# A change to a kernel

A Trainium2 kernel in Tile. Each change is traced through the code before it is run; then its result is given, and at the end why.

## The inputs

From the reference program:

~~~python
D_MODEL = 1024
BATCH = 1
SEQ = 1024
DEPTH = 1
DEC_BATCH = 8
DEC_SEQ = 8
PAST_LEN = 8192
PAGE_SIZE = 128
EPS = 1e-6
POOL_WINDOWS = (2, 4, 8, 16)
N_POOL_GROUPS = len(POOL_WINDOWS)
D_POOL = D_MODEL // 2
POOL_GROUP = D_POOL // N_POOL_GROUPS
POOL_BUF = max(POOL_WINDOWS) - 1
SSM_EXPAND = 2
D_INNER = SSM_EXPAND * D_MODEL
HEAD_DIM = 64
N_HEADS = D_INNER // HEAD_DIM
N_BC_GROUPS = 4
HEADS_PER_GROUP = N_HEADS // N_BC_GROUPS
D_STATE = 128
CONV_W = 4
D_XBC = D_INNER + 2 * N_BC_GROUPS * D_STATE
CHUNK = 128
N_BRANCH = 2
SPLITS = (D_POOL, 2 * D_POOL, 2 * D_POOL + D_INNER, 2 * D_POOL + D_INNER + D_XBC,
          2 * D_POOL + D_INNER + D_XBC + N_HEADS)
IN_COLS = 2 * D_POOL + D_INNER + D_XBC + N_HEADS + N_BRANCH * D_MODEL
kernel_name = "pool_ssd_gated_hybrid_step"
_drawn_inputs = setup_inputs
def setup_inputs(seed: int = 0) -> dict:
    key = jax.random.key(seed)
    ks = jax.random.split(key, 24)
    nrm = lambda k, shape, s: jax.random.normal(k, shape, jnp.float32) * s
    dt0 = jnp.exp(jax.random.uniform(ks[13], (DEPTH, N_HEADS), jnp.float32, np.log(1e-3), np.log(1e-1)))
    return {
        "x_prompt": nrm(ks[0], (BATCH, SEQ, D_MODEL), 1.0),
        "x_sample": nrm(ks[1], (DEC_BATCH, DEC_SEQ, D_MODEL), 1.0),
        "state_pool": nrm(ks[2], (DEPTH, DEC_BATCH, POOL_BUF, D_POOL), 1.0),
        "state_conv": nrm(ks[3], (DEPTH, DEC_BATCH, CONV_W - 1, D_XBC), 1.0),
        "state_ssm": nrm(ks[4], (DEPTH, DEC_BATCH, N_HEADS, HEAD_DIM, D_STATE), 0.5),
        "c_prompt": nrm(ks[5], (BATCH, D_MODEL), 1.0),
        "c_sample": nrm(ks[6], (DEC_BATCH, D_MODEL), 1.0),
        "w_ada": nrm(ks[7], (DEPTH, D_MODEL, 3 * D_MODEL), 0.5 * D_MODEL ** -0.5),
        "b_ada": nrm(ks[8], (DEPTH, 3 * D_MODEL), 0.02),
        "norm_g": 1.0 + nrm(ks[9], (DEPTH, D_MODEL), 0.05),
        "w_in": nrm(ks[10], (DEPTH, D_MODEL, IN_COLS), D_MODEL ** -0.5),
        "conv_w": nrm(ks[11], (DEPTH, CONV_W, D_XBC), CONV_W ** -0.5),
        "conv_b": nrm(ks[12], (DEPTH, D_XBC), 0.02),
        "dt_bias": dt0 + jnp.log(-jnp.expm1(-dt0)),
        "a_log": jnp.log(jax.random.uniform(ks[14], (DEPTH, N_HEADS), jnp.float32, 1.0, 16.0)),
        "d_skip": 1.0 + nrm(ks[15], (DEPTH, N_HEADS), 0.1),
        "ssm_norm_g": 1.0 + nrm(ks[16], (DEPTH, D_INNER), 0.05),
        "pool_w": nrm(ks[17], (DEPTH, N_POOL_GROUPS, POOL_GROUP, POOL_GROUP), POOL_GROUP ** -0.5),
        "pool_scale": 1.0 + nrm(ks[18], (DEPTH, D_POOL), 0.1),
        "w_pool_out": nrm(ks[19], (DEPTH, D_POOL, D_MODEL), D_POOL ** -0.5),
        "w_ssm_out": nrm(ks[20], (DEPTH, D_INNER, D_MODEL), D_INNER ** -0.5),
        "w_o": nrm(ks[21], (DEPTH, D_MODEL, D_MODEL), D_MODEL ** -0.5),
        "final_g": 1.0 + nrm(ks[22], (D_MODEL,), 0.05),
    }
def setup_inputs(seed=0):
    import zlib
    import numpy as np
    out = dict(_drawn_inputs(seed))
    spreads = {}
    factors = {'d_skip': 8.0, 'ssm_norm_g': 7.011, 'pool_scale': 5.987}
    for name, (base, spread) in spreads.items():
        noise = np.random.default_rng([zlib.crc32(name.encode()), seed]).standard_normal(out[name].shape)
        drawn = base * np.exp(spread * noise) if base else spread * noise
        out[name] = __import__('jax').numpy.asarray(drawn.astype(out[name].dtype))
    for name, factor in factors.items():
        out[name] = (out[name] * factor).astype(out[name].dtype)
    return out
~~~

## The kernel

This version passes the check below. Parts that the changes do not touch are left out, as marked.

~~~python
from contextlib import ExitStack
import concourse.bass as bass
import concourse.tile as tile
from concourse import mybir
from concourse.masks import make_identity
from concourse._compat import with_exitstack
F32 = mybir.dt.float32
F32R = mybir.dt.float32r
AF = mybir.ActivationFunctionType
ALU = mybir.AluOpType
PSUM = bass.MemoryType.PSUM
DRAM = bass.MemoryType.DRAM
PRI = 0
PRIO = 2000
PW = (1,)
RAW = 3
# ... lines 17 to 24 left out
P = 128
D = 1024
KT = D // P
SEQ = 1024
NB = 8
NS = 64
T = SEQ + NS
DI = 2048
NH = 32
# ... lines 34 to 36 left out
CH = 128
NC = SEQ // CH
EPS = 1e-6
C_UP, C_ZP, C_Z, C_X, C_DT, C_G = 0, 512, 1024, 3072, 6144, 6176
# ... lines 41 to 44 left out
HF, SB = T // 2, T // 4
# ... lines 46 to 53 left out
):
    nc = tc.nc
    uid = [0]
    def nm(s):
        uid[0] += 1
        return f"{s}_{uid[0]}"
    cp = ctx.enter_context(tc.tile_pool(name="cp", bufs=1))
    wp = ctx.enter_context(tc.tile_pool(name="wp", bufs=3))
    sm = ctx.enter_context(tc.tile_pool(name="sm", bufs=2))
# ... lines 63 to 66 left out
    def open_(name, bufs, side="left"):
        cm = tc.tile_pool(name=name, bufs=bufs, side=side, reuse_waits="tile")
# ... lines 69 to 71 left out
        for _ in range(n):
# ... lines 73 to 75 left out
    pa = open_("pa", 1)
    right = tc.tile_pool(name="tf", bufs=1, side="right", reuse_waits="tile")
# ... lines 78 to 82 left out
    def PB():
        return psB.tile([P, 512], F32, tag="ps", name=nm("ps"))
    def PA():
        return psA.tile([P, 512], F32, tag="mm", name=nm("mm"))
    def const(shape, name, dt=F32):
        return cp.tile(shape, dt, tag=name, name=name)
    load = nc.sync.dma_start
    store_ = nc.scalar.dma_start
    mm = nc.tensor.matmul
    act = nc.scalar.activation
    V = nc.vector
    ident = const([P, P], "ident")
# ... lines 95 to 97 left out
    nc.gpsimd.affine_select(blk, blk, [[-8, NB]], ALU.is_ge, 0.0, base=0, channel_multiplier=1)
    nc.gpsimd.affine_select(blk, blk, [[8, NB]], ALU.is_ge, 0.0, base=7, channel_multiplier=-1)
    ones = const([P, P], "ones")
    nc.gpsimd.memset(ones, 1.0)
    eps = const([P, 1], "eps")
    nc.gpsimd.memset(eps, EPS)
    rc = const([P, 15], "rc")
    for t in range(15):
        nc.gpsimd.memset(rc[:, t:t + 1], 1.0 / (t + 1))
# ... lines 107 to 113 stand in the diff
    store_(vb[40:44, :], pool_scale[0].rearrange("(m p) -> m p", p=P))
    act(c9, c9, AF.Silu)
    scT = const([P, KT, 32], "scT")
    nc.gpsimd.memset(scT, 0.0)
    ps = PB()
    for k in range(KT):
        nc.tensor.transpose(ps[:, k * 9:k * 9 + 9], c9[:, k * P:(k + 1) * P], ident[:9, :9])
    V.tensor_copy(scT[:, :, 0:9], ps[:, :72].rearrange("p (k b) -> p k b", b=9))
    vT = const([P, 44], "vT")
    ps = PB()
    nc.tensor.transpose(ps[:, :44], vb, ident[:44, :44])
    V.tensor_copy(vT, ps[:, :44])
    V.tensor_scalar(vT[:, 8:16], vT[:, 8:16], 1.0, None, ALU.add)
    pscl = vT[:, 40:44]
    def split(raw, ncols=P):
        hi = wp.tile([P, 4, P], F32R, tag="whi", name=nm("whi"), bufs=4)
        lo = wp.tile([P, 4, P], F32R, tag="wlo", name=nm("wlo"), bufs=4)
        act(hi[:, :, :ncols], raw[:, :, :ncols], AF.Copy)
        nc.gpsimd.tensor_tensor(lo[:, :, :ncols], raw[:, :, :ncols], hi[:, :, :ncols].bitcast(F32), ALU.subtract)
# ... lines 133 to 145 stand in the diff
    def wcols(c0):
        return lambda: prep(w_in[0, :, c0:c0 + P], KT)
    xr = []
    ss = const([P, 9], "ss")
    rs = const([P, 9], "rs")
    hh_ = [None] * KT
    hl_ = [None] * KT
    def x_load(i):
        n = P if i < 8 else NS
        xt = HS([P, D])
# ... lines 156 to 160 left out
            sqj = pa.tile([P, D], F32, tag="rawA", name=nm("sqj"), bufs=3)
# ... lines 162 to 180 left out
        for half in range(2):
# ... lines 182 to 185 left out
    def x0_turn(k, after=None):
# ... lines 187 to 199 left out
        for half in range(2):
# ... lines 201 to 211 left out
    for half in range(2):
        mr = pa.tile([P, 256], F32, tag="rawA", name=nm("mr"), bufs=3)
        act(mr, pm[half][:, :256], AF.Copy)
        ps = PB()
# ... lines 216 to 224 left out
    def h_group(g3):
# ... lines 226 to 231 left out
        for k in range(KT):
            t = tf[k][:, o:o + w]
            if g3 == 0:
                hh_[k] = H()
                src = t
            else:
                src = x_turn(g3, k)
            hi = hh_[k][:, o:o + w]
            sc, sh = md[:, 8 + k], md[:, k]
            direct = g3 == 0 and k < DIR
# ... lines 242 to 248 stand in the diff
                                sc[:, 1:9].unsqueeze(2).to_broadcast([P, NB, 8]), ALU.mult)
                V.tensor_tensor(ts_, ts_, sh[:, 1:9].unsqueeze(2).to_broadcast([P, NB, 8]), ALU.add)
            if not direct:
                ins = act(hi, t, AF.Copy)
            if g3 == 0:
                h_ins.append(ins)
# ... lines 255 to 263 left out
    def gemm(w, rh, rl, nk, done, blocks=GB):
        for _ in gemm_(w, rh, rl, nk, done, blocks):
            pass
    def gemm_(w, rh, rl, nk, done, blocks=GB):
        for o, n in blocks:
            ps = PA()
            for k in range(nk):
                hi, lo = w[k // 4]
                a, b = hi[:, k % 4, :], lo[:, k % 4, :]
                mm(ps[:, :n], a, rh[k][:, o:o + n], start=(k == 0), stop=False)
                mm(ps[:, :n], a, rl[k][:, o:o + n], start=False, stop=False)
                mm(ps[:, :n], b, rh[k][:, o:o + n], start=False, stop=(k == nk - 1))
            with tc.high_priority(PRI):
                done(o, n, ps)
            yield
    dtb = const([P, 2], "dtb")
# ... lines 280 to 293 stand in the diff
        nc.tensor.transpose(ps[:, 120:136], dx.rearrange("m h r -> m (h r)"), ident[:16, :16])
        V.tensor_copy(cvT, ps[:, :120])
        V.tensor_copy(Dv, ps[:, 120:136])
    def dram(name, shape):
        return dr.tile(list(shape), F32, tag=name, name=name)
    acs_d, E_d, dts_d = dram("acs_d", [NH, T]), dram("E_d", [NH, T]), dram("dts_d", [P, T])
    gs_d = [dram(f"gs{m}", [P, T]) for m in range(8)]
    gp_d = [dram(f"gp{m}", [P, T]) for m in range(8)]
    m1_d = [dram(f"m1{m}", [P, T]) for m in range(8)]
    yp_d = [dram(f"yp{m}", [P, T]) for m in range(4)]
# ... lines 304 to 312 left out
    def combine():
# ... lines 314 to 317 left out
        def part(lst, k, src, gps=False):
# ... lines 319 to 334 left out
    def pair_w(c0, c1, pri):
        def run():
            with tc.high_priority(pri):
                raws = []
                for j in range(2):
                    r = pa.tile([P, 4, 2, P], F32, tag="rawA", name=nm("rawA"), bufs=3)
                    rows_ = w_in[0, j * 512:(j + 1) * 512]
                    if c1 == c0 + P:
                        load(r, rows_[:, c0:c0 + 2 * P].rearrange("(k p) (t c) -> p k t c", p=P, c=P))
                    else:
                        for t, c in enumerate((c0, c1)):
                            load(r[:, :, t], rows_[:, c:c + P].rearrange("(k p) c -> p k c", p=P))
                    raws.append(r)
                b11, b12, b21, b22 = raws[0][:, :, 0], raws[0][:, :, 1], raws[1][:, :, 0], raws[1][:, :, 1]
                def diff(eng, x, y):
                    t = raw_()
                    eng.tensor_tensor(t, x, y, ALU.subtract)
                    return t
                w = [split(b11)]
                t1 = diff(V, b12, b11)
                t2 = diff(V, b22, t1)
                w.append(split(t2))
                w += [split(diff(nc.gpsimd, b22, b12)), split(t1), split(b21), split(diff(nc.gpsimd, t2, b21)), split(b22)]
            return w
        return run
# ... lines 360 to 372 left out
    def strassen(w, d0, d1):
        def tmp(tag):
            return pa.tile([P, 2, SB], F32, tag=tag, name=nm(tag))
        def add(x, y):
            return lambda s, p: V.tensor_tensor(y[:, s], x[:, s], p, ALU.add)
        def out(d, o, x, buf, op=ALU.add):
            def use(s, p):
                def put(dst, a=0, b=SB, v=lambda t: t):
                    V.tensor_tensor(dst, v(x[:, s, a:b]), v(p[:, a:b]), op)
                d(o + SB * s, SB, put, buf)
            return use
        def fourth(s, p):
            out(d1, HF, u3, c2)(s, p)
            add(u2, u2)(s, p)
        s1, u2, u3, c2 = tmp("s1"), tmp("u2"), tmp("u3"), tmp("c2")
        product(w[0], a_part(0, 0), lambda s, p: act(s1[:, s], p, AF.Copy))
        yield
        product(w[1], s_part(S2), add(s1, u2))
        yield
        product(w[2], s_part(S3), add(u2, u3))
        yield
        product(w[3], s_part(S1), fourth)
        yield
        product(w[4], a_part(0, 1), out(d0, 0, s1, s1))
        yield
        product(w[5], a_part(1, 1), out(d0, HF, u3, u3, ALU.subtract))
        yield
        product(w[6], lambda k, s: (hh_[k][:, HF + SB * s:HF + SB * s + SB], hl_[k][:, HF + SB * s:HF + SB * s + SB]),
                out(d1, 0, u2, u2))
# ... lines 402 to 414 stand in the diff
            act(buf[:, s], buf[:, s], func)
            if s:
# ... lines 417 to 425 stand in the diff
            ps = PA()
            for kk in range(2):
# ... lines 428 to 434 stand in the diff
            store_(dts_d[:, o:o + n], s[:, :n])
    gas = []
    def GA(shape):
        return gas[0].tile(list(shape), F32, tag="GA", name=nm("GA"), bufs=7)
    def small(shape, tag, bufs):
        return gas[0].tile(list(shape), F32, tag=tag, name=nm(tag), bufs=bufs)
# ... lines 441 to 450 stand in the diff
            if e < n:
                comb(us[:, :, 15:23], e, n, lambda t: t.rearrange("p (b t) -> p b t", t=8))
        yield done
        V.memset(up[:, 0:15], 0.0)
        ps = PB()
        nc.tensor.transpose(ps[:, :120], stp, ident[:120, :120])
# ... lines 457 to 464 stand in the diff
        o15, o64 = [sm.tile([n, P], F32, tag="o27", name=nm("o15")) for n in (15, NS)]
        act(o15, ps[:15, :P], AF.Copy)
        act(o64, ps[:NS, P:2 * P], AF.Copy)
        store_(new_pool_p[0, 0, :, gi * P:(gi + 1) * P], o15)
        store_(new_pool_s[0, :, 7:15, gi * P:(gi + 1) * P], o64)
        a = up
        av = us
        for l in range(L):
# ... lines 473 to 475 left out
            bv = small([P, NB, 23], "bv", 2)
            V.tensor_tensor(b[:, o0:], a[:, o0:15 + SEQ], a[:, o0 - st:15 + SEQ - st], ALU.add)
            V.tensor_tensor(bv[:, :, o0:], av[:, :, o0:], av[:, :, o0 - st:23 - st], ALU.add)
            a, av = b, bv
        wn = WINS[gi]
        d = GA([P, T])
        V.scalar_tensor_tensor(d[:, :SEQ], a[:, 15:], 1.0 / wn, up[:, 15:], ALU.mult, ALU.subtract)
        e = sm.tile([P, 15], F32, tag="edge", name=nm("edge"), bufs=1)
        V.tensor_tensor(e[:, :wn - 1], a[:, 15:15 + wn - 1], rc[:, :wn - 1], ALU.mult)
# ... lines 485 to 490 stand in the diff
            mm(ps[:, :n], pwt, d[:, o:o + n], start=True, stop=True)
# ... lines 492 to 502 stand in the diff
        tags = iter(("s1", "u2", "u3", "c2", "s1", "u2"))
        def sink(dst):
            def done(o, n, ps):
                buf = pa.tile([P, HF], F32, tag=next(tags), name=nm("g0"))
                act(buf[:, :n], ps[:, :n], AF.Sigmoid)
                store_(dst[:, o:o + n], buf[:, :n])
            return done
        dn = [sink(gs_d[0]), sink(gs_d[1])]
        for bi in range(3):
            if bi:
                h_group(bi)
            for t in range(2):
# ... lines 515 to 525 stand in the diff
        def done(o, n, comb, buf):
            e = min(o + n, SEQ) - o
            comb(rp[:, 3 + o:3 + o + e], 0, e)
            if e < n:
                comb(seg[:, :, 3:11], e, n, lambda t: t.rearrange("p (b t) -> p b t", t=8))
        yield done
        t27 = sm.tile([P, 27], F32, tag="t27", name=nm("t27"))
        nc.gpsimd.tensor_copy(t27.rearrange("p (s t) -> p s t", t=3),
                              rp[:, SEQ:SEQ + 99].rearrange("p (s t) -> p s t", t=11)[:, :, 0:3])
        ps = PB()
# ... lines 536 to 539 left out
        store_(new_conv_s[0, :, :, mc * P:(mc + 1) * P], o27[3:27])
        n = CW_ - 3
        d = GA([P, CW_])
        act(d[:, :n], rp[:, 0:n], AF.Identity, scale=cvT[:, mc:mc + 1], bias=cvT[:, 96 + mc:97 + mc])
        for k in range(1, 4):
            V.scalar_tensor_tensor(d[:, :n], rp[:, k:k + n], cvT[:, 24 * k + mc:24 * k + mc + 1], d[:, :n],
                                   ALU.mult, ALU.add)
        s64 = sm.tile([P, NB, 8], F32, tag="rsm", name=nm("s64"))
        act(d[:, :SEQ], d[:, :SEQ], AF.Silu)
# ... lines 549 to 554 stand in the diff
        nc.gpsimd.memset(maskS, 1.0)
        nc.gpsimd.affine_select(maskS, maskS, [[8, NB], [1, 8]], ALU.is_ge, 0.0, base=0, channel_multiplier=-1)
        nc.gpsimd.affine_select(maskS, maskS, [[-8, NB], [0, 8]], ALU.is_ge, 0.0, base=0, channel_multiplier=1)
        nc.gpsimd.tensor_copy(blkS.rearrange("p (b i) -> p b i", i=8), blk.unsqueeze(2).to_broadcast([NS, NB, 8]))
        for rr in range(3):
            nc.gpsimd.tensor_copy(blk3[32 * rr:32 * rr + 32], blk[:32, 0:4])
        F = 9 * NH
        s0 = sp.tile([P, 8 * P], F32, tag="dec", name="s0", bufs=2)
        s1 = sp.tile([P, NS], F32, tag="bt", name="s1", bufs=2)
        load(s0, dts_d[:, :SEQ])
# ... lines 565 to 570 stand in the diff
            if c0 == 8:
                V.memset(ps[NS:, :P], 0.0)
            cs = range(c0, min(c0 + 4, 9))
            for c in cs:
                n = P if c < 8 else NS
                nc.tensor.transpose(ps[:n, (c - c0) * P:(c - c0 + 1) * P], s0[:, c * P:c * P + n] if c < 8 else s1, ident)
            V.tensor_reduce(x[:, c0 * NH:(c0 + len(cs)) * NH].rearrange("p (c h) -> p c h", h=NH),
                            ps[:, :len(cs) * P].rearrange("p (c r h) -> p c h r", r=4, h=NH),
                            axis=mybir.AxisListType.X, op=ALU.add)
# ... lines 580 to 588 left out
        for kk in (15, 13, 11, 9, 7, 5, 3):
            V.scalar_tensor_tensor(p, p, 1.0 / kk, s2, ALU.add, ALU.mult)
        V.scalar_tensor_tensor(p, p, 1.0, e, ALU.add, ALU.mult)
        dt = dtT.rearrange("p c h -> p (c h)")
        V.scalar_tensor_tensor(dt, p, 2.0, r, ALU.mult, ALU.add)
        A = sp.tile([P, NH], F32, tag="A", name="A", bufs=1)
        load(A, a_log[0].partition_broadcast(P))
        with tc.issue_after(e_ins.ins):
            act(A, A, AF.Exp)
# ... lines 598 to 603 stand in the diff
        pt = PB()
        mm(pt[:, :256], ones, a[:, :256], start=True, stop=True)
        mm(pt[:NS, 256:F], blkS, a[:NS, 256:F], start=True, stop=True)
        ac = acT.rearrange("p c h -> p (c h)")
        wd = wdT.rearrange("p c h -> p (c h)")
        for n, f in ((P, slice(0, 256)), (NS, slice(256, F))):
            V.tensor_copy(ac[:n, f], pa_[:n, f])
            V.tensor_tensor(wd[:n, f], pt[:n, f], ac[:n, f], ALU.subtract)
            act(wd[:n, f], wd[:n, f], AF.Exp, scale=-1.0)
            V.tensor_tensor(wd[:n, f], wd[:n, f], dt[:n, f], ALU.mult)
        sel3 = sp.tile([NS, 2, 3, 32], F32, tag="hst", name="sel3", bufs=2)
# ... lines 615 to 625 stand in the diff
            ps = PB()
            for c in cs:
                m = P if c < 8 else NS
                nc.tensor.transpose(ps[:NH, (c - c0) * P:(c - c0) * P + m], acT[:m, c, :], ident[:m, :m])
            at = sp.tile([P, 512], F32, tag="xd", name=nm("at"), bufs=2)[:NH]
            V.tensor_copy(at[:, :n], ps[:NH, :n])
            store_(acs_d[:, c0 * P:c0 * P + n], at[:, :n])
# ... lines 633 to 639 stand in the diff
        if c < NC:
            nc.gpsimd.affine_select(dec, dec, [[0, 8], [1, P]], ALU.is_ge, FAR, base=0, channel_multiplier=-1)
        else:
# ... lines 643 to 648 stand in the diff
        S = P if c < NC else NS
        for hh in range(2):
            load(E2[64 * hh:64 * hh + 64],
                 E_d[8 * g:8 * g + 8, c * P:c * P + S].rearrange("(q h) t -> h q t", h=2)[hh].partition_broadcast(64))
    def inner(xd, dec, S):
        pi = PB()
        for h in range(8):
            q, hh = divmod(h, 2)
            mm(pi[64 * hh:64 * hh + 64, q * S:(q + 1) * S], xd[:S, h, :], dec[:S, h], start=True, stop=True)
        return pi[:, :4 * S].rearrange("p (q i) -> p q i", i=S)
    def spt(shape, tag, bufs, dt=F32):
        return sp.tile(list(shape), dt, tag=tag, name=nm(tag), bufs=bufs)
    def ssd_samples(g):
        S = NS
        xb = spt([P, 6, NS], "hst", 2)
        load(xb, xbc_d[g][:, :, SEQ:])
        Bf, Cf = xb[:, 4], xb[:, 5]
        E2 = spt([P, 4, NS], "hst", 2)
# ... lines 667 to 672 stand in the diff
            h0 = spt([P, 4, P], "h0", 3)
            load(h0, state_ssm[0, 4 * hf:4 * hf + 4, 8 * g + 2 * q:8 * g + 2 * q + 2].rearrange("b h p n -> (h p) b n"))
            h0s[j] = h0
        h0_load(0)
        yield
        px = PB()
        for q in range(4):
            nc.tensor.transpose(px[:S, q * P:(q + 1) * P], xb[:, q], ident)
        pc = PB()
        mm(pc[:S, :S], Bf, Cf, start=True, stop=True)
        xd = spt([P, 8, 64], "xd", 2)
        V.tensor_tensor(xd[:S], px[:S].rearrange("p (h d) -> p h d", d=64),
                        dtT[:S, NC, 8 * g:8 * g + 8].unsqueeze(2).to_broadcast([S, 8, 64]), ALU.mult)
        V.tensor_tensor(dec, dec, pc[:S, :S].unsqueeze(1).to_broadcast([S, 8, S]), ALU.mult)
        h0_load(1)
        yield
# ... lines 689 to 694 stand in the diff
                "p q (r i) -> p q r i", i=32)
            nc.gpsimd.tensor_copy(rep, xb[:, 0:5, 32 * hf:32 * hf + 32].unsqueeze(2).to_broadcast([P, 5, 3, 32]))
            px = PB()
            for q in range(4):
                nc.tensor.transpose(px[:96, q * P:(q + 1) * P], rep[:, q].rearrange("p r i -> p (r i)"), ident)
            pb = PB()
            nc.tensor.transpose(pb[:96, :P], rep[:, 4].rearrange("p r i -> p (r i)"), ident)
# ... lines 702 to 706 left out
            act(xh[:96], xsf[:96], AF.Copy)
            V.tensor_tensor(xh[64:96], xsf[64:96], xh[64:96].bitcast(F32), ALU.subtract)
            bx = spt([P, P], "bt", 2, F32R)
            act(bx[:96], pb[:96, :P], AF.Copy)
            V.tensor_tensor(bx[32:64], pb[32:64, :P], bx[32:64].bitcast(F32), ALU.subtract)
            Bb = spt([P, 4, P], "dec", 2, F32R)
            V.tensor_tensor(Bb[:96], bx[:96].bitcast(F32).unsqueeze(1).to_broadcast([96, 4, P]),
                            blk3.unsqueeze(2).to_broadcast([96, 4, P]), ALU.mult)
# ... lines 715 to 720 stand in the diff
                if q < 4:
                    j = 4 * hf + q
                    if j + 2 < 8:
                        h0_load(j + 2)
                    pt = PB()
                    for b in range(4):
                        nc.tensor.transpose(pt[:, b * P:(b + 1) * P], h0s[j][:, b, :], ident)
                    hts[q] = spt([P, 512], ("hT", "yt")[q % 2], 1)
                    act(hts[q], pt, AF.Copy)
                if q > 0:
# ... lines 731 to 737 left out
                    pu = PB()
                    mm(pu, xh[:96, r * P:(r + 1) * P], Bb[:96].rearrange("p b n -> p (b n)"), start=True, stop=True)
                    for b in range(4):
                        cc_ = 32 * hf + 8 * b + 7
                        V.scalar_tensor_tensor(h0[:, b, :], h0[:, b, :], E2[:, r, cc_:cc_ + 1],
                                               pu[:, b * P:(b + 1) * P], ALU.mult, ALU.add)
                    store_(new_ssm_s[0, 4 * hf:4 * hf + 4, 8 * g + 2 * r:8 * g + 2 * r + 2]
                           .rearrange("b h p n -> (h p) b n"), h0)
                if q < 4:
# ... lines 747 to 752 stand in the diff
            tn = spt([P, 4, P], "yt", 1)[:, :, :32]
            V.tensor_tensor(tn.rearrange("p q (b i) -> p q b i", i=8),
                            pn.rearrange("p (q b i) -> p q b i", q=4, i=32)[:, :, :, 0:8],
                            E2[:, :, 32 * hf:32 * hf + 32].rearrange("p q (b i) -> p q b i", i=8), ALU.mult)
            th = t[:, :, 32 * hf:32 * hf + 32]
            V.tensor_tensor(th, th, tn, ALU.add)
            yield
        store_(ys_d[g], t)
# ... lines 761 to 767 left out
    def upair(gi):
        return pair(C_UP + gi * P, C_ZP + gi * P, u_unit(gi), zp_unit(gi))
    def gpair(c0, func, d):
        return pair(c0, c0 + P, to_dram(func, d[0]), to_dram(func, d[1]), PRIO if c0 == C_Z else PRI)
    zpairs = [gpair(C_Z + m * P, AF.Silu, (z_d[m // 4][:, m % 4], z_d[m // 4][:, m % 4 + 1])) for m in range(0, 16, 2)]
    gpairs = [gpair(C_G + m * P, AF.Sigmoid, gp_d[m:m + 2]) for m in range(0, 8, 2)]
    gpairs += [gpair(C_G + D + m * P, AF.Sigmoid, gs_d[m:m + 2]) for m in range(2, 8, 2)]
    light = zpairs + gpairs
    heavy = [upair(3)]
    for g in range(NG):
# ... lines 778 to 784 stand in the diff
        nxt = 0
        done_w = 0
        for i, (pf, run) in enumerate(units):
            if pf is not None:
                while nxt < len(widx) and nxt <= done_w + ahead:
                    pend[widx[nxt]] = units[widx[nxt]][0]()
                    nxt += 1
                done_w += 1
                it = run(pend.pop(i))
                for _ in it or ():
                    if beside is not None:
# ... lines 796 to 801 stand in the diff
        out, j = [], 0
        for i, u in enumerate(main):
            out.append(u)
            e = (i + 1) * len(side) // len(main)
            out += side[j:e]
            j = e
        return out
    def to_conv():
        nonlocal right
        right.__exit__(None, None, None)
        right = tc.tile_pool(name="ga", bufs=1, side="right", reuse_waits="tile")
        gas.append(right.__enter__())
    def to_ssd():
        nonlocal right, sd, sp, mask, maskS, blkS, dtT, acT, wdT, wd3, blk3, Elb
        right.__exit__(None, None, None)
        sd_cm = tc.tile_pool(name="sd", bufs=1, side="right", reuse_waits="tile")
        sd = sd_cm.__enter__()
        right_all.append(sd_cm)
        def one(shape, name):
            return sd.tile(shape, F32, tag=name, name=name, bufs=1)
        mask, maskS, blkS = one([P, P], "mask"), one([NS, NB, 8], "maskS"), one([NS, NS], "blkS")
        dtT, acT, wdT = one([P, 9, NH], "dtT"), one([P, 9, NH], "acT"), one([P, 9, NH], "wdT")
# ... lines 824 to 831 stand in the diff
    x_norm(1)
    x_norm(2)
# ... lines 834 to 852 stand in the diff
    close(3)
    right.__exit__(None, None, None)
    gp = open_("gp", 8)
    gq = open_("gq", 2)
    cl = open_("cl", 2)
    right = tc.tile_pool(name="ck", bufs=2, side="right", reuse_waits="tile")
    ck = right.__enter__()
    def G(shape=(P, T), dt=F32):
        return gp.tile(list(shape), dt, tag="G", name=nm("G"))
    def R(shape=(P, T), dt=F32):
        return gq.tile(list(shape), dt, tag="R", name=nm("R"), bufs=2)
    ny = [1]
    def Y4(dt=F32R):
        ny[0] += 1
        return (gq if ny[0] // 2 % 2 else gp).tile([P, 4, T], dt, tag="Y", name=nm("Y"), bufs=2)
# ... lines 868 to 911 stand in the diff
            y = R()
            load(y, yp_d[gi])
            act(ph[:, gi], y, AF.Copy)
            V.tensor_tensor(pl[:, gi], y, ph[:, gi].bitcast(F32), ALU.subtract)
        ph_.extend(ph[:, gi] for gi in range(4))
        pl_.extend(pl[:, gi] for gi in range(4))
    ph_, pl_ = [], []
    def P_unit(m):
        def run(w):
            sg = R()
            load(sg, gp_d[m])
            def done(o, n, ps):
                V.tensor_tensor(sg[:, o:o + n], ps[:, :n], sg[:, o:o + n], ALU.mult)
            yield from gemm_(w, ph_, pl_, 4, done)
            store_(m1_d[m], sg)
# ... lines 927 to 929 left out
    def ckt(shape, tag, bufs=2):
# ... lines 931 to 944 left out
    def sample_end(g):
        sz = ckt([P, 4, P], "sz")[:, :, :NS]
        load(sz, z_d[g][:, :, SEQ:])
        v = ckt([P, 4, P], "v")[:, :, :NS]
        load(v, ys_d[g])
        finish(g, SEQ, NS, v, sz)
    def chunk(g, c):
        o = c * P
        xb = ckt([P, 6, P], "xb", 3)
        load(xb, xbc_d[g][:, :, o:o + P])
        Bf, Cf = xb[:, 4], xb[:, 5]
# ... lines 956 to 961 stand in the diff
        sz = ckt([P, 4, P], "sz")
        load(sz, z_d[g][:, :, o:o + P])
        px = PB()
        for q in range(4):
            nc.tensor.transpose(px[:, q * P:(q + 1) * P], xb[:, q], ident)
        pbc = PB()
        nc.tensor.transpose(pbc[:, :P], Bf, ident)
        mm(pbc[:, P:2 * P], Bf, Cf, start=True, stop=True)
# ... lines 970 to 1006 left out
        if c == NC - 1:
            pt = PB()
            for q in range(4):
                nc.tensor.transpose(pt[:, q * P:(q + 1) * P], hn[:, q * P:(q + 1) * P], ident)
            fo = ckt([P, 4, P], "fo", 1)
            act(fo, pt.rearrange("p (q n) -> p q n", n=P), AF.Copy)
            store_(new_ssm_p[0, 0, 8 * g:8 * g + 8].rearrange("(q h) p n -> (h p) q n", h=2), fo)
    def S_unit(g, m, done):
        def run(w):
# ... lines 1016 to 1022 stand in the diff
            def done(o, n, ps, a=acc[m]):
                act(a[:, o:o + n], ps[:, :n], AF.Copy)
        else:
            def done(o, n, ps, a=acc[m]):
                V.tensor_tensor(a[:, o:o + n], ps[:, :n], a[:, o:o + n], ALU.add)
        return done
# ... lines 1029 to 1036 stand in the diff
    left = iter(())
    def pieces():
        ws = {}
        nxt = 0
        for i, (pf, run) in enumerate(prods):
            while nxt < len(prods) and nxt <= i + 1:
                ws[nxt] = prods[nxt][0]()
# ... lines 1044 to 1062 stand in the diff
            next(seq[i + 1])
        products(i + 0.4)
        next(seq[i], None)
        if i % NC == 3:
# ... lines 1067 to 1072 stand in the diff
    right.__exit__(None, None, None)
    right_all.pop().__exit__(None, None, None)
    close(1)
    mp = ctx.enter_context(tc.tile_pool(name="mp", bufs=8, side="right", reuse_waits="tile"))
    mq = open_("mq", 5)
    def M(shape=(P, T), dt=F32):
        return mq.tile(list(shape), dt, tag="m", name=nm("m"))
    def M8(shape, dt=F32R):
        return mp.tile(list(shape), dt, tag="m8", name=nm("m8"))
    rstd = sq_acc
    for o, n in BLK:
        ps = PB()
# ... lines 1085 to 1092 left out
    def wo_prep(k, mem):
        if k < 4:
            hi, lo = w4[0][:, k, :D], w4[1][:, k, :D]
        else:
            hi, lo = mem((P, D), F32R), mem((P, D), F32R)
        for half in range(2):
            c = slice(half * 512, half * 512 + 512)
            raw = raw_([P, 512])
            load(raw, w_o[0, k * P:(k + 1) * P, c])
            act(hi[:, c], raw, AF.Copy)
# ... lines 1103 to 1109 stand in the diff
            for part in wo[k]:
                for half in range(2):
                    mm(pso[half], sh, part[:, half * 512:half * 512 + 512],
                       start=(k == 0 and part is wo[k][0]), stop=(k == 7 and part is wo[k][1]))
        samples.append(sample_mm)
        hi, lo = mem((P, SEQ), F32R), mem((P, SEQ), F32R)
        for o, n in (((0, 384), (384, 384), (768, 256)) if k == 7 else ((0, SEQ),)):
            act(hi[:, o:o + n], acc[k][:, o:o + n], AF.Copy)
# ... lines 1118 to 1136 left out
    def tail_unit(m):
        pf, run_ = S_unit(3, m, m_done)
        def run(w):
            for _ in run_(w):
                pass
            if m < 5:
                wo_prep(m, M)
            if m < 7:
                m_split(m, M8 if m < 4 else G)
            if m < 5:
                with tc.high_priority(PRIO):
                    samples[m]()
# ... lines 1149 to 1160 left out
    def w2k(tag):
        return wp.tile([P, 512], F32, tag=tag, name=nm("half"), bufs=4)
# ... lines 1163 to 1170 left out
    for half in range(2):
# ... lines 1172 to 1181 left out
        for half in range(2):
# ... lines 1183 to 1187 left out
        for half in range(2):
# ... lines 1189 to 1193 left out
        ps = PB()
# ... lines 1195 to 1198 left out
        for half in range(2):
# ... lines 1200 to 1213 left out
        for j, (c0, cw) in enumerate(cuts):
# ... lines 1215 to 1250 left out
def kernel(**inputs):
# ... lines 1252 to 1256 left out
    for name in _INS:
        a = _np.ascontiguousarray(inputs[name])
        arrays[f"in_{name}"] = a
        args.append(nc.dram_tensor(f"in_{name}", a.shape, mybir.dt.from_np(a.dtype), kind="ExternalInput").ap())
    for i, (shape, dtype) in enumerate(_OUTS):
        dt = mybir.dt.from_np(_np.dtype(dtype))
        args.append(nc.dram_tensor(f"out_{i}", shape, dt, kind="ExternalOutput").ap())
# ... lines 1264 to 1267 left out
~~~

## The check

Each version is built for the chip and then run in the instruction-level simulator with its race detector on. The run must end, and the outputs must be finite and agree with the reference within bounds. A version can fail by a data race, a semaphore race, a deadlock, NaN or inf, wrong values, a read of memory that it has not written, or a refusal by the build. The simulator fills memory that was never written with NaN and refuses most reads of bytes that still belong to an earlier tile. Tile gives a tile its slot at its first write; tiles of one tag take their slots in the order in which the code first writes them, while other ready work may be reordered; a deadlock over slots is found when the kernel is built. The race detector takes semaphore waits and drains, with what follows from them, as order. Queue order serves between TensorE's matmuls and transposes, except in the row-tile case below; on another engine it does not order a compute instruction's write after an earlier compute instruction's read, whatever the distance. It also counts as data races, when nothing orders them, two engines on one PSUM bank and 32-partition quadrant, reads included; two matmuls from different row tiles of one tiling mode into one bank and quadrant; and two Pool instructions in which different Q7 cores both read or both write the same 16 partitions, the cores being counted from each operand's start partition. A wait on an engine's compute instruction covers its earlier compute instructions. Most reads of SBUF or PSUM bytes last written under another tensor's name are refused, padding included.

## Change 1, to the kernel above

~~~diff
--- before.py
+++ after.py
@@ -107,7 +107,7 @@
     c9 = HS([NB + 1, D])
     store_(c9[0:1, :], c_prompt)
     store_(c9[1:NB + 1, :], c_sample)
-    vb = sm.tile([44, P], F32, tag="stc", name="vb")
+    vb = sm.tile([44, P], F32, tag="stc", name="vb", bufs=4)
     store_(vb[0:16, :], b_ada[0, 0:2048].rearrange("(m p) -> m p", p=P))
     store_(vb[16:24, :], norm_g[0].rearrange("(m p) -> m p", p=P))
     store_(vb[24:40, :], ssm_norm_g[0].rearrange("(m p) -> m p", p=P))
@@ -133,13 +133,16 @@
         return hi, lo
     def raw_(shape=(P, 4, P)):
         return wp.tile(list(shape), F32, tag="raw", name=nm("raw"), bufs=RAW)
-    def prep(src, nk, gain=None):
+    def prep(src, nk, gain=None, on_act=False):
         out = []
         with tc.high_priority(PRI):
             for k0 in range(0, nk, 4):
                 raw = raw_()
                 load(raw, src[k0 * P:(k0 + 4) * P, :].rearrange("(k p) c -> p k c", p=P))
-                if gain is not None:
+                if on_act:
+                    for k in range(4):
+                        act(raw[:, k], raw[:, k], AF.Copy, scale=gain[:, k:k + 1])
+                elif gain is not None:
                     nc.gpsimd.tensor_tensor(raw, raw, gain.unsqueeze(2).to_broadcast([P, 4, P]), ALU.mult)
                 out.append(split(raw))
         return out
@@ -242,7 +245,10 @@
             if direct:
                 ins = act(hi, src[:, :w], AF.Identity, scale=sc[:, 0:1], bias=sh[:, 0:1])
             with (tc.issue_after(los[k - TLAG].ins) if k - TLAG in los and g3 == 0 else ExitStack()):
-                V.tensor_scalar(t[:, :e], src[:, :e], sc[:, 0:1], sh[:, 0:1], ALU.mult, ALU.add)
+                if g3 and k % 2:
+                    act(t[:, :e], src[:, :e], AF.Identity, scale=sc[:, 0:1], bias=sh[:, 0:1])
+                else:
+                    V.tensor_scalar(t[:, :e], src[:, :e], sc[:, 0:1], sh[:, 0:1], ALU.mult, ALU.add)
             if e < w:
                 ts_ = t[:, e:w].rearrange("p (b i) -> p b i", i=8)
                 V.tensor_tensor(ts_, src[:, e:w].rearrange("p (b i) -> p b i", i=8),
@@ -280,14 +286,14 @@
     Dv = const([P, 16], "Dv")
     cvT = pa.tile([P, 120], F32, tag="cvT", name="cvT")
     def late_loads():
-        va = sm.tile([120, P], F32, tag="stc", name="va")
+        va = sm.tile([120, P], F32, tag="stc", name="va", bufs=4)
         load(va[0:96, :], conv_w[0].rearrange("k (m p) -> (k m) p", p=P))
         load(va[96:120, :], conv_b[0].rearrange("(m p) -> m p", p=P))
         V.memset(dtb, 0.0)
         load(dtb[0:NH, 0:1], dt_bias[0].rearrange("(h o) -> h o", o=1))
         dk = sm.tile([16, 2], F32, tag="rsm", name="dk")
         load(dk, d_skip[0].rearrange("(m h) -> m h", h=2))
-        dx = sm.tile([16, 2, 64], F32, tag="stc", name="dx")
+        dx = sm.tile([16, 2, 64], F32, tag="stc", name="dx", bufs=4)
         V.tensor_copy(dx, dk.unsqueeze(2).to_broadcast([16, 2, 64]))
         ps = PB()
         nc.tensor.transpose(ps[:, :120], va, ident[:120, :120])
@@ -402,13 +408,25 @@
     def pair(c0, c1, f0, f1, pri=PRI):
         def run(w):
             its = [f0, f1]
-            yield from strassen(w, *[next(it) for it in its])
+            for n, _ in enumerate(strassen(w, *[next(it) for it in its])):
+                if n == 2:
+                    while later:
+                        next(later.pop(0), None)
+                yield
             yield
             for it in its:
-                for _ in it:
-                    pass
-        return (pair_w(c0, c1, pri), run)
+                next(it, None)
+            later.extend(its)
+        get_w = pair_w(c0, c1, pri)
+        def ws():
+            w = get_w()
+            for it in (f0, f1):
+                next(it)
+            return w
+        return (ws, run)
+    later = []
     def to_dram(func, dst):
+        yield
         def done(o, n, comb, buf):
             s = (o % HF) // SB
             comb(buf[:, s])
@@ -417,9 +435,8 @@
                 store_(dst[:, o + n - HF:o + n], buf.rearrange("p s n -> p (s n)"))
         yield done
     def dt_w():
-        raw = [raw_() for _ in range(2)]
-        for i in range(2):
-            load(raw[i][:, :, :NH], w_in[0, i * 512:(i + 1) * 512, C_DT:C_DT + NH].rearrange("(k p) c -> p k c", p=P))
+        raw = pa.tile([P, KT, NH], F32, tag="rawA", name="dtw", bufs=3)
+        load(raw, w_in[0, :, C_DT:C_DT + NH].rearrange("(k p) c -> p k c", p=P))
         return raw
     def dt_unit(w):
         for i, (o, n) in enumerate(BLK):
@@ -428,7 +445,7 @@
                 for part in (hh_, hl_):
                     for r in range(4):
                         k = 4 * kk + r
-                        mm(ps[32 * r:32 * r + 32, :n], w[kk][:, r, :NH], part[k][:, o:o + n].bitcast(F32),
+                        mm(ps[32 * r:32 * r + 32, :n], w[:, k, :], part[k][:, o:o + n].bitcast(F32),
                            start=(kk == 0 and part is hh_), stop=(kk == 1 and part is hl_))
             s = pa.tile([P, HF], F32, tag=("s1", "u2", "u3")[i], name=nm("dts"))
             act(s[:, :n], ps[:, :n], AF.Identity, bias=dtb[:, 0:1])
@@ -441,10 +458,13 @@
     yp_ = [None] * 4
     def u_unit(gi):
         L = gi + 1
+        stp = sm.tile([120, P], F32, tag="stc", name=nm("stp"), bufs=4)
+        load(stp, state_pool[0, :, :, gi * P:(gi + 1) * P].rearrange("b t c -> (b t) c"))
+        pwt = sm.tile([P, P], F32, tag="stc", name=nm("pwt"), bufs=4)
+        load(pwt, pool_w[0, gi])
+        yield
         up = GA([P, 15 + SEQ])
         us = small([P, NB, 23], "us", 1)
-        stp = sm.tile([120, P], F32, tag="stc", name=nm("stp"))
-        load(stp, state_pool[0, :, :, gi * P:(gi + 1) * P].rearrange("b t c -> (b t) c"))
         def done(o, n, comb, buf):
             e = min(o + n, SEQ) - o
             comb(up[:, 15 + o:15 + o + e], 0, e)
@@ -457,8 +477,6 @@
         V.tensor_copy(us[:, :, 0:15], ps[:, :120].rearrange("p (b t) -> p b t", t=15))
         u64 = sm.tile([P, NB, 8], F32, tag="rsm", name=nm("u64"))
         nc.gpsimd.tensor_copy(u64, us[:, :, 15:23])
-        pwt = sm.tile([P, P], F32, tag="stc", name=nm("pwt"))
-        load(pwt, pool_w[0, gi])
         ps = PB()
         nc.tensor.transpose(ps[:15, :P], up[:, SEQ:SEQ + 15], ident)
         nc.tensor.transpose(ps[:NS, P:2 * P], u64.rearrange("p b t -> p (b t)"), ident)
@@ -485,6 +503,7 @@
         V.tensor_tensor(d[:, :wn - 1], e[:, :wn - 1], up[:, 15:15 + wn - 1], ALU.subtract)
         V.scalar_tensor_tensor(d[:, SEQ:].rearrange("p (b t) -> p b t", t=8), av[:, :, 15:], 1.0 / wn,
                                us[:, :, 15:], ALU.mult, ALU.subtract)
+        yield
         y = GA([P, T])
         for o, n in BLK:
             ps = PB()
@@ -492,11 +511,13 @@
             act(y[:, o:o + n], ps[:, :n], AF.Copy, scale=pscl[:, gi:gi + 1])
         yp_[gi] = y
     def zp_unit(gi):
+        yield
         sz = GA([P, T])
         def done(o, n, comb, buf):
             comb(sz[:, o:o + n])
             act(sz[:, o:o + n], sz[:, o:o + n], AF.Silu)
         yield done
+        yield
         V.tensor_tensor(sz, yp_[gi], sz, ALU.mult)
         store_(yp_d[gi], sz)
     def first_unit(w):
@@ -515,11 +536,12 @@
                 gemm(w[t], hh_, hl_, KT, dn[t], blocks=(BLK[bi],))
     CW_ = SEQ + 3 + 11 * NB
     def conv_unit(mc, dst):
+        stc = sm.tile([24, P], F32, tag="stc", name=nm("stc"), bufs=4)
+        load(stc, state_conv[0, :, :, mc * P:(mc + 1) * P].rearrange("b t c -> (b t) c"))
+        yield
         rp = GA([P, CW_ + 8])
         seg = rp[:, SEQ + 3:CW_].rearrange("p (b t) -> p b t", t=11)
         V.memset(rp[:, 0:3], 0.0)
-        stc = sm.tile([24, P], F32, tag="stc", name=nm("stc"))
-        load(stc, state_conv[0, :, :, mc * P:(mc + 1) * P].rearrange("b t c -> (b t) c"))
         ps = PB()
         nc.tensor.transpose(ps[:, :24], stc, ident[:24, :24])
         act(seg[:, :, 0:3], ps[:, :24].rearrange("p (b t) -> p b t", t=3), AF.Copy)
@@ -549,6 +571,37 @@
         act(s64, d[:, SEQ + 3:CW_].rearrange("p (b t) -> p b t", t=11)[:, :, 0:8], AF.Silu)
         store_(dst[:, :SEQ], d[:, :SEQ])
         store_(dst[:, SEQ:], s64.rearrange("p b t -> p (b t)"))
+    gate_d = dram("gate_d", [NB + 1, D])
+    sel9 = const([P, NB + 1], "sel9")
+    nc.gpsimd.tensor_tensor(sel9, ident[:, 0:9], ident[:, 32:41], ALU.add)
+    nc.gpsimd.tensor_tensor(sel9, sel9, ident[:, 64:73], ALU.add)
+    nc.gpsimd.tensor_tensor(sel9, sel9, ident[:, 96:105], ALU.add)
+    def gate_unit(half):
+        c = slice(2 * D + half * 512, 2 * D + half * 512 + 512)
+        def ws():
+            out = []
+            for j in range(4):
+                w = GA([P, 2, 512])
+                load(w, w_ada[0, 2 * j * P:(2 * j + 2) * P, c].rearrange("(k p) c -> p k c", p=P))
+                out.append(w)
+            bg = small([NB + 1, 512], "bg", 1)
+            load(bg, b_ada[0, c].partition_broadcast(NB + 1))
+            return out, bg
+        def run(w):
+            w, bg = w
+            pg = PB()
+            for kk in range(2):
+                for r in range(4):
+                    k = 4 * kk + r
+                    mm(pg[32 * r:32 * r + 32, :], scT[:, k, :], w[k // 2][:, k % 2], start=(kk == 0), stop=(kk == 1))
+            gs = pa.tile([P, 512], F32, tag="c2", name=nm("gs"))
+            act(gs, pg, AF.Copy)
+            yield
+            ps = PB()
+            mm(ps[:NB + 1, :], sel9, gs, start=True, stop=True)
+            V.tensor_tensor(bg, ps[:NB + 1, :], bg, ALU.add)
+            store_(gate_d[:, half * 512:half * 512 + 512], bg)
+        return (ws, run)
     def dt_end():
         nc.gpsimd.memset(mask, 1.0)
         nc.gpsimd.affine_select(mask, mask, [[1, P]], ALU.is_ge, 0.0, base=0, channel_multiplier=-1)
@@ -565,6 +618,7 @@
         load(s1, dts_d[:, SEQ:])
         def tmp(tag, bufs):
             return sp.tile([P, 512], F32, tag=tag, name=nm(tag), bufs=bufs)[:, :F]
+        yield
         x = tmp("xd", 2)
         for c0 in (0, 4, 8):
             ps = PB()
@@ -598,6 +652,9 @@
         a = q
         V.tensor_tensor(a.rearrange("p (c h) -> p c h", h=NH), dtT,
                         A.unsqueeze(1).to_broadcast([P, 9, NH]), ALU.mult)
+        yield
+        yield
+        yield
         pa_ = PB()
         mm(pa_[:, :256], mask, a[:, :256], start=True, stop=True)
         mm(pa_[:NS, 256:F], maskS.rearrange("p b i -> p (b i)"), a[:NS, 256:F], start=True, stop=True)
@@ -615,11 +672,12 @@
         for hf in range(2):
             nc.gpsimd.tensor_copy(sel3[:, hf], ident[:NS, 32 * hf:32 * hf + 32].unsqueeze(1).to_broadcast([NS, 3, 32]))
         wdt = wdT[:NS, 8, :]
+        act(Elb.rearrange("p c h -> p (c h)"), pt[:, :256], AF.Exp, scale=-1.0)
+        yield
         ps = PB()
         for hf in range(2):
             mm(ps[:96, hf * NH:(hf + 1) * NH], sel3[:, hf].rearrange("p r i -> p (r i)"), wdt, start=True, stop=True)
         V.tensor_copy(wd3.rearrange("p a h -> p (a h)"), ps[:96, :2 * NH])
-        act(Elb.rearrange("p c h -> p (c h)"), pt[:, :256], AF.Exp, scale=-1.0)
         for c0 in range(0, 9, 4):
             cs = range(c0, min(c0 + 4, 9))
             n = sum(P if c < 8 else NS for c in cs)
@@ -633,7 +691,7 @@
             E = sp.tile([P, 512], F32, tag="h0", name=nm("E"), bufs=3)[:NH]
             act(E[:, :n], at[:, :n], AF.Exp, scale=-1.0)
             store_(E_d[:, c0 * P:c0 * P + n], E[:, :n])
-    SSTEPS = 13
+    SSTEPS = 17
     def decays(dec, g, c):
         S = P if c < NC else NS
         load(dec, acs_d[8 * g:8 * g + 8, c * P:c * P + S].partition_broadcast(S))
@@ -643,6 +701,8 @@
             dS = dec.rearrange("p h (b i) -> p h b i", i=8)
             nc.gpsimd.affine_select(dS, dS, [[0, 8], [8, NB], [1, 8]], ALU.is_ge, FAR, base=0, channel_multiplier=-1)
             nc.gpsimd.affine_select(dS, dS, [[0, 8], [-8, NB], [0, 8]], ALU.is_ge, FAR, base=0, channel_multiplier=1)
+    def exps(dec, g, c):
+        S = P if c < NC else NS
         for h in range(8):
             act(dec[:, h], dec[:, h], AF.Exp, bias=acT[:S, c, 8 * g + h:8 * g + h + 1], scale=-1.0)
     def load_E(E2, g, c):
@@ -667,6 +727,7 @@
         load_E(E2, g, NC)
         dec = spt([P, 8, P], "dec", 2)[:NS, :, :NS]
         decays(dec, g, NC)
+        exps(dec, g, NC)
         h0s = {}
         def h0_load(j):
             hf, q = divmod(j, 4)
@@ -689,6 +750,7 @@
         t = spt([P, 4, P], "xd", 2)[:, :, :NS]
         for q in range(4):
             act(t[:, q], xb[:, q], AF.Copy, scale=Dv[:, 4 * g + q:4 * g + q + 1])
+        yield
         V.tensor_tensor(t, inner(xd, dec, S), t, ALU.add)
         for hf in range(2):
             rep = spt([P, 5, 2, 3, 16], "yt", 1).rearrange("p q a r i -> p q (a r i)").rearrange(
@@ -715,6 +777,7 @@
             cz = spt([P, 4, 32], "cz", 2)
             V.memset(cz, 0.0)
             V.tensor_copy(cz[:, :, 0:8], Cf[:, 32 * hf:32 * hf + 32].rearrange("p (b i) -> p b i", i=8))
+            yield
             po = None
             hts = {}
             for q in range(5):
@@ -747,6 +810,7 @@
                     yield
             yo = spt([P, 512], "hT", 1)
             act(yo, po, AF.Copy)
+            yield
             pn = PB()
             for q in range(4):
                 nc.tensor.transpose(pn[:, q * P:(q + 1) * P], yo[:, q * P:(q + 1) * P], ident)
@@ -778,7 +842,7 @@
         heavy += [xpair(g, 0), xpair(g, 1), bcpair(g)]
         if g < 3:
             heavy.append(upair(2 - g))
-    LAST = 6
+    LAST = 8
     def run_units(units, ahead=1, beside=None):
         pend = {}
         widx = [i for i, u in enumerate(units) if u[0] is not None]
@@ -796,6 +860,8 @@
                         beside()
             else:
                 run(None)
+        while later:
+            next(later.pop(0), None)
     def plain(f):
         return (None, lambda w: f())
     def weave(main, side):
@@ -824,8 +890,9 @@
         wd3, blk3, Elb = one([96, 2, NH], "wd3"), one([96, 4], "blk3"), one([P, NC, NH], "Elb")
         right = tc.tile_pool(name="sp", bufs=2, side="right", reuse_waits="tile")
         sp = right.__enter__()
-        with tc.high_priority(PRIO):
-            dt_end()
+        dt_steps.append(dt_end())
+        next(dt_steps[0])
+    dt_steps = []
     right_all = []
     sd = sp = mask = maskS = blkS = dtT = acT = wdT = wd3 = blk3 = Elb = None
     h_group(0)
@@ -834,19 +901,21 @@
     units = [(lambda: w_first, first_unit), plain(late_loads), (dt_w, dt_unit), plain(combine), plain(to_conv), light[0]]
     units.append(plain(lambda: load(new_pool_s[0, :, 0:7, :], state_pool[0, :, 8:15, :])))
     units += weave(heavy, light[1:-LAST])
+    for at in (9, 14):
+        units.insert(at, gate_unit(at // 10))
     units.append(plain(to_ssd))
     run_units(units)
     side = iter([it for g in range(NG) for it in [ssd_samples(g)] * SSTEPS])
-    done_ = [0.0, 0]
+    due, made_ = [0.0], [0]
+    FIRST = 8
     def samples_beside():
-        done_[0] += 4 * SSTEPS / (7 * LAST - 9)
-        if done_[0] > 0:
-            while done_[1] < done_[0]:
-                done_[1] += 1
-                it = next(side, None)
-                if it is not None:
-                    next(it, None)
-    done_[0] = -4 * SSTEPS * 8 / (7 * LAST - 9)
+        due[0] += 1
+        if due[0] <= FIRST:
+            next(dt_steps[0], None)
+            return
+        while made_[0] < (due[0] - FIRST) * 4 * SSTEPS / (7 * LAST - FIRST - 2):
+            made_[0] += 1
+            next(next(side, iter(())), None)
     run_units(light[-LAST:], 1, samples_beside)
     for it in side:
         next(it, None)
@@ -868,44 +937,6 @@
     sq_acc = gq.tile([P, T], F32, tag="sq", name="sq_acc", bufs=1)
     acc = [None] * 8
     yh, yl = [None] * NG, [None] * NG
-    gate_d = dram("gate_d", [NB + 1, D])
-    gate_r = dram("gate_r", [4, NB + 1, D])
-    g4 = []
-    pg = [None]
-    def gate_w(i):
-        half, kk = divmod(i, 2)
-        out = []
-        for r in range(4):
-            tag = ("raw", "raw", "whi", "wlo")[r]
-            raw = wp.tile([P, 512], F32, tag=tag, name=nm("gw"), bufs=RAW if r < 2 else 4)
-            k = 4 * kk + r
-            load(raw, w_ada[0, k * P:(k + 1) * P, 2 * D + half * 512:2 * D + half * 512 + 512])
-            out.append(raw)
-        return out
-    def gate_part(i):
-        half, kk = divmod(i, 2)
-        def run(w):
-            if kk == 0:
-                pg[0] = PB()
-            for r in range(4):
-                mm(pg[0][32 * r:32 * r + 32, :], scT[:, 4 * kk + r, :], w[r], start=(kk == 0), stop=(kk == 1))
-            if kk:
-                if half == 0:
-                    g4.append(G([P, D]))
-                act(g4[0][:, half * 512:half * 512 + 512], pg[0], AF.Copy)
-                if half:
-                    gate_end()
-            yield
-        return (lambda: gate_w(i), run)
-    def gate_end():
-        bg = G([NB + 1, D])
-        load(bg, b_ada[0, 2 * D:3 * D].partition_broadcast(NB + 1))
-        for r in range(4):
-            store_(gate_r[r], g4[0][32 * r:32 * r + NB + 1, :])
-            gr = G([NB + 1, D])
-            load(gr, gate_r[r])
-            nc.gpsimd.tensor_tensor(bg, bg, gr, ALU.add)
-        store_(gate_d, bg)
     def p_split():
         ph, pl = Y4(), Y4()
         for gi in range(4):
@@ -956,6 +987,8 @@
         dec = ckt([P, 8, P], "dec", 3)
         decays(dec, g, c)
         yield
+        exps(dec, g, c)
+        yield
         if c > 0:
             E2 = ckt([P, 4, P], "E2")
             load_E(E2, g, c)
@@ -1016,7 +1049,7 @@
             rh = [yh[g][:, q] for q in range(4)]
             rl = [yl[g][:, q] for q in range(4)]
             yield from gemm_(w, rh, rl, 4, done(m))
-        return (lambda: prep(w_ssm_out[0, g * 512:(g + 1) * 512, m * P:(m + 1) * P], 4, vT[:, 24 + 4 * g:28 + 4 * g]), run)
+        return (lambda: prep(w_ssm_out[0, g * 512:(g + 1) * 512, m * P:(m + 1) * P], 4, vT[:, 24 + 4 * g:28 + 4 * g], g == 3), run)
     def s_done(m):
         if acc[m] is None:
             acc[m] = G()
@@ -1029,8 +1062,6 @@
     prods = []
     for m in range(8):
         prods.append(P_unit(m))
-        if m % 2:
-            prods.append(gate_part(m // 2))
     for g in range(NG - 1):
         prods += [S_unit(g, m, s_done) for m in range(8)]
     made = 0
@@ -1044,19 +1075,15 @@
                 nxt += 1
             yield from run(ws.pop(i))
     pc_ = pieces()
-    HOLD = 2.0
-    steps = [(0, 0), (8 + HOLD, 28), (16 + HOLD, 52), (24 + HOLD, 76), (32 + HOLD, 100)]
+    RATE = 2.56
     def products(t):
         nonlocal made
-        for (t0, n0), (t1, n1) in zip(steps, steps[1:]):
-            if t0 <= t <= t1:
-                due = n0 + (n1 - n0) * (t - t0) / (t1 - t0)
-        while made < due:
+        while made < RATE * t:
             next(pc_, None)
             made += 1
     p_split()
     seq = [chunk(g, c) for g in range(NG) for c in range(NC)]
-    for i in (0, 1, 2, 0):
+    for i in (0, 1, 2, 0, 1, 0):
         next(seq[i])
     for i in range(len(seq)):
         if i + 1 < len(seq):
@@ -1067,6 +1094,8 @@
             sample_end(i // NC)
         if i + 3 < len(seq):
             next(seq[i + 3])
+        if i + 2 < len(seq):
+            next(seq[i + 2])
         products(i + 1.0)
     for _ in pc_:
         pass
@@ -1103,7 +1132,7 @@
             (V if k > 4 and half else nc.gpsimd).tensor_tensor(lo[:, c], raw, hi[:, c].bitcast(F32), ALU.subtract)
         wo[k] = (hi, lo)
     def m_split(k, mem):
-        sh = sm.tile([P, P], F32R, tag="stc", name=nm("sh"))
+        sh = sm.tile([P, P], F32R, tag="stc", name=nm("sh"), bufs=4)
         act(sh[:, 0:NS], acc[k][:, SEQ:], AF.Copy)
         V.tensor_tensor(sh[:, NS:P], acc[k][:, SEQ:], sh[:, 0:NS].bitcast(F32), ALU.subtract)
         def sample_mm():
~~~

### Trace

1. Hunks, in order.
- `vb`, `va`, `dx`, `stp`, `pwt`, `stc`, `sh`: tag `stc` goes from 2 to 4 slots of 512 B.
- `prep`: new `on_act` path, ACT scaling of `raw`.
- `h_group`: odd k with g3 > 0 moves to ACT.
- `pair`/`later`: unit tails are deferred, and a first `next` is made in `ws`.
- `dt_w`: one `rawA` tile [128, 8, 32].
- `u_unit`, `zp_unit`, `conv_unit`, `to_dram`: an extra first yield, some tail yields.
- `gate_d`, `sel9`, `gate_unit`: the gate work moves to tags `GA`, `bg`, `c2`.
- `dt_end` becomes a generator.
- `SSTEPS` 13 to 17; `exps` is split from `decays`; `ssd_samples` gains yields.
- `LAST` 6 to 8; `units.insert`; a new `samples_beside`; the old gate code is removed; chunk pacing and `RATE`.

2. `prep` with `on_act`: `raw[:, k]` is [128, 128], the scale `gain[:, k:k+1]` is [128, 1], and `nk` is 4, so columns 36 to 39 of `vT` pair with k = 0..3. ScalarE accepts a per-partition pointer scale. The in-place write is ordered by Tile before `split` reads it. Closed by `act(raw[:, k], raw[:, k], AF.Copy, scale=gain[:, k:k + 1])`.

3. `h_group`: Identity with scale `sc[:, 0:1]` and bias `sh[:, 0:1]` computes what the VectorE `mult`/`add` did. Same bytes `t[:, :e]`; only the engine differs.

4. Does `pair` step each generator the right number of times? `u_unit`: `ws` makes step 1 (loads), `run` makes step 2 and receives `done`, the closing loop makes step 3 (up to `d`), and `later` makes step 4 (`y`). `zp_unit`: step 3 stops at the bare yield, step 4 reads `yp_[gi]`. `later` holds u before zp, so `yp_[gi]` is set first. `conv_unit` and `to_dram` end at step 3, and a further `next(..., None)` is harmless. `strassen` has six yields, n = 0..5, so n == 2 occurs.

5. `dt_unit`: `w[:, k, :]` with k = 4*kk + r selects rows 128k..128k+127, as before; shape [128, 32]. At dt time `rawA` holds `dtw` and two tiles of `light[0]`: three slots, three tiles.

6. Gate values: `pg` fills all four 32-partition quadrants, because `scT` has 32 columns, zeroed beyond 9. `sel9[p, j]` is 1 for p = j, 32+j, 64+j, 96+j, so `mm(ps[:NB + 1, :], sel9, gs, ...)` adds the four partials. `bg` is added and `gate_d` stored under its own name for both halves: `at // 10` gives 0 and 1.

7. `GA` slots (7) around gate 0. Units: 7 is `upair(3)`, 8 the first x pair, 9 gate 0. Before unit 8 runs, gate 0's four `w` are prefetched; `d` and `sz` of `upair(3)` still live, making 6. `rp` of f0 is the seventh, and `rp` of f1 would be the eighth. Is that a cycle? `d` is freed once the three `y` matmuls have written three PSUM tiles, which needs no `y` slot. With one more bank held by f1's `stc` transpose, four `ps` tiles suffice. Then `y` needs a slot; the `w` tiles are freed by gate 0's matmuls, whose `pg` follows the two conv transposes, none of which needs a `GA` tile beyond the two `rp`. So it hinges on `psB` having four slots or more; that line is left out and not guessed at.

8. Gate 1: prefetched before `upair(2)`. `up`, `sz`, four `w` and the first level tile make 7; the second level waits for the `w` tiles. Gate 1's `pg` is the next `ps` tile after the unit's transposes, since `y` is deferred to the pair after the gate. Its matmuls can therefore go ahead and free them.

9. `dt_end`: yields are one after `tmp`, three before `pa_`, one after `Elb`. `to_ssd` takes the first; `samples_beside` gives up to 8 more steps, of which 5 are needed. So `acs_d` and `E_d` are stored before any sample step. No PSUM tile spans a yield there; the moved `Elb` exponential ends `pt`.

10. `ssd_samples` against `SSTEPS`. Old yields: one after `h0_load(0)`, one after `h0_load(1)`, and per `hf` four under `if q < 4:` (q = 0..3) plus one after `V.tensor_tensor(th, th, tn, ALU.add)`. Total 2 + 2*5 = 12. The thirteenth `next` runs past the last yield to `store_(ys_d[g], t)`. That matches `SSTEPS = 13` exactly, and a hidden further yield would have cut the old store off.

11. New yields: one before `V.tensor_tensor(t, inner(xd, dec, S), t, ALU.add)`, outside the `hf` loop; one after `cz` and one after `act(yo, po, AF.Copy)`, both inside it. That adds 1 + 2*2 = 5, giving 17 yields. Eighteen `next` calls are needed. `[ssd_samples(g)] * SSTEPS` supplies 17.

12. By hand for g = 0: calls 1 and 2 reach the two early yields, 3 the new one, 4 to 10 the seven of `hf` 0, 11 to 17 the seven of `hf` 1. Call 17 stops at the yield after `th` is added for `hf` 1. The next entry of `side` is g = 1's generator.

13. Does anything else finish it? `for it in side: next(it, None)` only drains the remaining entries of the same list, and `next(next(side, iter(())), None)` takes from that list too. Neither gives an eighteenth step, and dropping a suspended generator does not run its tail. So `store_(ys_d[g], t)` is emitted for none of g = 0..3.

14. Reader: `sample_end(g)` executes `load(v, ys_d[g])`, then `finish(g, SEQ, NS, v, sz)`. `ys_d[g]` has no other printed writer, so the load takes bytes no instruction wrote.

15. Chunk pacing: c steps through `decays`, `exps`, then `E2`; the primer `(0, 1, 2, 0, 1, 0)` and the extra `seq[i + 2]` step fit the added yield. `RATE` changes only order; the rest of `pc_` is drained.

16. Ranking: the missing `ys_d` store is certain on every schedule. The slot question of step 7 depends on an unseen count and is only possible. If the unwritten read is not refused itself, NaN would follow from it. Forecast: a failure by reading `ys_d` that was never written.

Verdict before the run: it reads memory that it has not written, or goes out of bounds (chance of passing: 4 in 100).

### Result

The version produced NaN or inf.

~~~text
NonfiniteError: ys0_387 has 32768 nan elements, 100%
~~~

## Trying a fix

Steps 10 to 14 found this fault: `ys0_387` is likely `ys_d[0]`, and 32768 = 128 * 4 * 64 is the whole tile that `store_(ys_d[g], t)` should fill. `SSTEPS = 17` set it off; seventeen yields require eighteen entries per generator.

~~~diff
--- before.py
+++ after.py
@@ -692,5 +692,5 @@
             act(E[:, :n], at[:, :n], AF.Exp, scale=-1.0)
             store_(E_d[:, c0 * P:c0 * P + n], E[:, :n])
-    SSTEPS = 17
+    SSTEPS = 18
     def decays(dec, g, c):
         S = P if c < NC else NS
~~~

The eighteenth call passes the last yield and issues the store for each g before the next generator starts. `side` grows from 68 to 72 entries; `samples_beside` scales with `SSTEPS`, and the final loop drains any remainder. The store adds no tile and, for its data, waits only on `t`, though it holds that `xd` slot longer. `dt_end` still gets its six calls and `chunk` its four. The main risk is a later fault hidden by the NaN. Chance of passing: 88 in 100.

The patched version passed the check.

The pass confirms that one more call per sample generator was all the check lacked; it was not run on a chip. The patch cures the fault: every `store_(ys_d[g], t)` is now emitted. It gives up no part of the change; `side` only grows from 68 to 72 entries. The hidden later fault that the forecast feared did not show. No printed line shows another place to mend.

## Why change 1 failed

The rule is the code's own: a generator with a tail after its last yield needs at least one call more than it has yields. Before the change, `ssd_samples` met it with nothing to spare, 13 calls for 12 yields, and only that count protected the store.

A chip would be harmed: the store is missing from the program, so the load would fetch whatever that DRAM held; not run.

The trace in hindsight. The forecast named the right fault; the verdict classed it as a read of unwritten memory, while the check reported it as NaN. Steps 11 to 13 decided it, and they hold. Step 16 left open whether that read is itself refused or turns up as NaN; the message shows NaN.

Step 7 rested on a left-out line, the slot count of `psB`. The patched version keeps those `GA` and PSUM lines unchanged and passes, so the slot doubts of steps 7 and 8 are settled for the check, though the count stays unseen. Step 10 also inferred the absence of a yield in left-out lines from `SSTEPS = 13`; the pass with 18 agrees.

To carry over. When yields are added to a generator that is driven a fixed number of times, count yields through every loop trip and, where code follows the last yield, require at least one more call, since that code, here a store, is otherwise never emitted.
